# A change to a kernel

A Trainium2 kernel in Tile for eight cores. Each change is traced through the code before it is run; then its result is given, and at the end why.

## The inputs

From the reference program:

~~~python
D_MODEL = 1024
BATCH = 1
SEQ = 256
DEPTH = 2
CHUNK = 64
N_MIXERS = 2
N_HEADS = 16
HEAD_DIM = D_MODEL // N_HEADS
IDX_HEADS = 8
IDX_DIM = 64
TOPK_MAX = 256
Q_BLOCK = 128
ATTN_SPLITS = (D_MODEL, 2 * D_MODEL, 3 * D_MODEL,
               3 * D_MODEL + IDX_HEADS * IDX_DIM,
               3 * D_MODEL + IDX_HEADS * IDX_DIM + IDX_DIM)
ATTN_PROJ = 3 * D_MODEL + IDX_HEADS * IDX_DIM + IDX_DIM + IDX_HEADS
SSM_WIDTH = D_MODEL
SSM_GROUP = 16
SSM_GROUPS = SSM_WIDTH // SSM_GROUP
SSM_STATE = 64
SSM_GROUP_BLOCK = 16
D_FF = 2816
CONV_WIDTH = 3
EPS = 1e-6
kernel_name = 'hybrid_dsa_s5_convffn_adaln'
_drawn_inputs = setup_float32
def setup_float32(seed: int = 0) -> dict:
    key = jax.random.key(0)
    ks = jax.random.split(key, 24)
    f32 = jnp.float32
    n_attn = (DEPTH + 1) // 2
    n_ssm = DEPTH // 2
    G, P, GS = SSM_GROUPS, SSM_STATE, SSM_GROUP
    def nrm(k, shape, std):
        return std * jax.random.normal(k, shape, f32)
    lam_im_base = math.pi * jnp.arange(P, dtype=f32)
    return {
        'x': nrm(ks[0], (BATCH, SEQ, D_MODEL), 1.0),
        'c': nrm(ks[1], (BATCH, D_MODEL), 1.0),
        'mod_w': nrm(ks[2], (DEPTH, D_MODEL, 6 * D_MODEL), 0.5 * D_MODEL ** -0.5),
        'mod_b': nrm(ks[3], (DEPTH, 6 * D_MODEL), 0.02),
        'norm_mix_g': 1.0 + nrm(ks[4], (DEPTH, D_MODEL), 0.02),
        'norm_ffn_g': 1.0 + nrm(ks[5], (DEPTH, D_MODEL), 0.02),
        'attn_w_in': nrm(ks[6], (n_attn, D_MODEL, ATTN_PROJ), D_MODEL ** -0.5),
        'attn_w_out': nrm(ks[7], (n_attn, D_MODEL, D_MODEL), D_MODEL ** -0.5),
        'ssm_w_in': nrm(ks[8], (n_ssm, D_MODEL, SSM_WIDTH), D_MODEL ** -0.5),
        'ssm_lam_re': -0.5 + nrm(ks[9], (n_ssm, G, P), 0.01),
        'ssm_lam_im': lam_im_base + nrm(ks[10], (n_ssm, G, P), 0.01),
        'ssm_log_dt': jax.random.uniform(ks[11], (n_ssm, G), f32,
                                         minval=math.log(1e-3), maxval=math.log(1e-1)),
        'ssm_b_re': nrm(ks[12], (n_ssm, G, P, GS), (2.0 * GS) ** -0.5),
        'ssm_b_im': nrm(ks[13], (n_ssm, G, P, GS), (2.0 * GS) ** -0.5),
        'ssm_c_re': nrm(ks[14], (n_ssm, G, GS, P), 0.5),
        'ssm_c_im': nrm(ks[15], (n_ssm, G, GS, P), 0.5),
        'ssm_d': nrm(ks[16], (n_ssm, G, GS), 1.0),
        'ssm_w_glu': nrm(ks[17], (n_ssm, SSM_WIDTH, 2 * D_MODEL), SSM_WIDTH ** -0.5),
        'ffn_w_up': nrm(ks[18], (DEPTH, D_MODEL, 2 * D_FF), D_MODEL ** -0.5),
        'ffn_conv_w': nrm(ks[19], (DEPTH, CONV_WIDTH, 2 * D_FF), CONV_WIDTH ** -0.5),
        'ffn_conv_b': nrm(ks[20], (DEPTH, 2 * D_FF), 0.02),
        'ffn_w_down': nrm(ks[21], (DEPTH, D_FF, D_MODEL), D_FF ** -0.5),
        'final_g': 1.0 + nrm(ks[22], (D_MODEL,), 0.02),
    }
def setup_float32(seed=0):
    import zlib
    import numpy as np
    out = dict(_drawn_inputs(seed))
    spreads = {}
    factors = {'norm_mix_g': 2.717,
     'norm_ffn_g': 6.643,
     'ssm_lam_re': 200.0,
     'ffn_conv_b': 7.192,
     'final_g': 24.568,
     'ssm_lam_im': 64.0,
     'ssm_log_dt': 64.0,
     'ssm_b_re': 64.0,
     'ssm_b_im': 64.0,
     'ssm_c_re': 64.0,
     'ssm_c_im': 64.0}
    for name, (base, spread) in spreads.items():
        noise = np.random.default_rng([zlib.crc32(name.encode()), seed]).standard_normal(out[name].shape)
        drawn = base * np.exp(spread * noise) if base else spread * noise
        out[name] = __import__('jax').numpy.asarray(drawn.astype(out[name].dtype))
    for name, factor in factors.items():
        out[name] = (out[name] * factor).astype(out[name].dtype)
    return out
def setup_inputs():
    return {k: jnp.asarray(v).astype(jnp.bfloat16) for k, v in setup_float32(0).items()}
~~~

## The kernel

This version passes the check below. Parts that the changes do not touch are left out, as marked.

~~~python
import numpy as np
import ml_dtypes
from concourse import mybir, bass
BF = mybir.dt.bfloat16
F16 = mybir.dt.float16
F32 = mybir.dt.float32
ACT = mybir.ActivationFunctionType
ALU = mybir.AluOpType
AX = mybir.AxisListType
G8 = [list(range(8))]
ALLAX = ("core_a", "core_b", "hbm")
NEG = -1.0e30
EPS = 1e-6
LCH = 4
NCH = 64
def input_shard_spec():
    return {
        "x": (None, ALLAX, None),
        "c": (None, ALLAX),
        "mod_w": (None, ALLAX, None),
        "ssm_w_in": (None, None, ALLAX),
        "ssm_lam_re": (None, ALLAX, None),
# ... lines 23 to 31 left out
def _ap(t, off, dims):
    b = t[:]
    return bass.AP(b.tensor, b.offset + off, [list(b.ap[0])] + [list(d) for d in dims])
def kernel(tc, ins, outs):
    nc = tc.nc
    out = outs[0]
    V, S, T, P = nc.vector, nc.scalar, nc.tensor, nc.gpsimd
    SYNC = mybir.DependencyInfo(mybir.DependencyClass.Sync, mybir.DependencyReason.DATA)
# ... lines 40 to 66 left out
    NF = f32c.shape[1]
# ... lines 68 to 72 left out
    c_adm = nc.inline_tensor(adm, name="c_adm")
    c_f32 = nc.inline_tensor(f32c, name="c_f32")
    c_bf = nc.inline_tensor(bfc, name="c_bf")
    c_i16 = nc.inline_tensor(np.eye(128, dtype=np.float16), name="c_i16")
    from contextlib import ExitStack
    es = ExitStack()
    with es:
# ... lines 80 to 84 left out
        pp = es.enter_context(tc.psum_pool(name="pp", bufs=1))
        wk = es.enter_context(tc.sbuf_pool(name="wk", bufs=2))
        cnt = [0]
        def bank(dt=F32, pool=None):
            cnt[0] += 1
            n = 512 if dt == F32 else 1024
            return (pool or ps).tile([128, n], dt, name=f"bk{cnt[0]}", tag="bank")
        def banks2():
            cnt[0] += 1
            return p2.tile([128, 2, 512], F32, name=f"bb{cnt[0]}", tag="bank2")
        def sb(shape, dt, name, tag=None):
            return wp.tile(shape, dt, name=name, **({"tag": tag} if tag else {}))
        def after(a, b):
            tc.add_manual_dep(a.ins, b.ins.name, SYNC)
        paced = []
        def load(out, in_, pace=True):
            d = nc.sync.dma_start(out=out, in_=in_)
            if pace:
                if len(paced) >= 2:
                    after(d, paced[-2])
                paced.append(d)
            return d
        def exchange(*moves):
            with tc.collective(replica_groups=G8, shared_outs=[m[1] for m in moves], sems=len(moves)) as cc:
                incs = []
                for (kind, o, i, pat), sem in zip(moves, cc.sems):
                    incs.append(cc.remote_dma_broadcast_einops(o, i, remote_sem=sem, **{kind: pat}))
                for (kind, o, i, pat), sem, inc in zip(moves, cc.sems, incs):
                    cc.wait_inc(sem, inc, acquire=[o])
        AG = "R p f -> S p R f"
        A2A = "R P S F -> S P R F"
        jobs = []
        def pump(n):
            while n and jobs:
                try:
                    next(jobs[0])
                    n -= 1
                except StopIteration:
                    jobs.pop(0)
        def drain(j):
            if j in jobs:
                jobs.remove(j)
            for _ in j:
                pass
        wsrc = sb([128, 512], BF, "wsrc")
        V.memset(wsrc[:], 0.0)
        def warm(n):
            b = bank(pool=pp)
            for _ in range(n):
                T.matmul(b[:], wsrc[:, 0:128], wsrc[:], start=True, stop=True)
        cT = sb([128, 1], BF, "cT")
        nc.sync.dma_start(out=cT[:], in_=ins["c"].rearrange("a p -> p a"))
        mw = [sb([128, 8192], BF, f"mw{l}", f"big{l}") for l in range(2)]
        xo = sb([32, 1024], BF, "xo", "t2d")
        nc.scalar.dma_start(out=xo[:], in_=ins["x"][0])
        for i in range(2):
            nc.sync.dma_start(out=mw[0][:, 1024 * i:1024 * i + 1024], in_=ins["mod_w"][0][:, 1024 * i:1024 * i + 1024])
        bfk = sb([128, 256], BF, "bfk")
        nc.scalar.dma_start(out=bfk[:], in_=c_bf[:, :])
        rows = sb([128, 2, 128], BF, "rows")
        nc.scalar.dma_start(out=rows[0:96, 0, :], in_=ins["mod_b"].rearrange("l (k p) -> (l k) p", p=128))
        nc.scalar.dma_start(out=rows[0:16, 1, :], in_=ins["norm_mix_g"].rearrange("l (k p) -> (l k) p", p=128))
        f32k = sb([128, NF], F32, "f32k")
        nc.sync.dma_start(out=f32k[:], in_=c_f32[:, :])
        ldt = sb([128, 8], BF, "ldt")
        nc.sync.dma_start(out=ldt[:], in_=ins["ssm_log_dt"][0].partition_broadcast(128))
        lrow = sb([8, 4, 64], BF, "lrow")
        for i in range(2):
            nc.scalar.dma_start(out=lrow[:, i, :], in_=ins["ssm_lam_re"][0])
            nc.sync.dma_start(out=lrow[:, 2 + i, :], in_=ins["ssm_lam_im"][0])
        nc.sync.dma_start(out=rows[16:32, 1, :], in_=ins["norm_ffn_g"].rearrange("l (k p) -> (l k) p", p=128))
        nc.sync.dma_start(out=rows[32:40, 1, :], in_=ins["final_g"].rearrange("(k p) -> k p", p=128))
        widx = sb([128, 8, 584], BF, "widx", "dgs")
        awin = ins["attn_w_in"][0].rearrange("(k p) c -> p k c", p=128)
        nc.sync.dma_start(out=widx[:], in_=awin[:, :, 3072:3656])
        pid = nc.sync.partition_id()
        wqkv = sb([128, 3, 8, 128], BF, "wqkv", "wdn1")
        for i in (1, 2):
            load(wqkv[:, i], awin[:, :, bass.ds(pid * 128 + 1024 * i, 128)])
        admt = sb([32, 256], F32, "admt")
        nc.sync.dma_start(out=admt[:], in_=c_adm[bass.ds(pid, 1), :, :].rearrange("a p f -> (a p) f"))
        id16 = sb([128, 128], F16, "id16")
        nc.sync.dma_start(out=id16[:], in_=c_i16[:, :])
        bA = sb([128, 8, 16], BF, "bA")
        bB = sb([128, 8, 16], BF, "bB")
        bre = ins["ssm_b_re"][0].rearrange("g p c -> p g c")
        bim = ins["ssm_b_im"][0].rearrange("g p c -> p g c")
        nc.sync.dma_start(out=bA[0:64], in_=bre)
        nc.sync.dma_start(out=bA[64:128], in_=bim)
        nc.sync.dma_start(out=bB[0:64], in_=bim)
        nc.sync.dma_start(out=bB[64:128], in_=bre)
        for i in range(2):
            load(mw[0][:, 2048 + 2048 * i:4096 + 2048 * i], ins["mod_w"][0][:, 2048 + 2048 * i:4096 + 2048 * i])
        idb = bfk[:, 0:128]
        repb = bfk[0:32, 128:256]
        selm = f32k[:, 0:32]
        gmask = f32k[:, 32:40]
# ... lines 182 to 196 left out
        cwT = sb([128, 3, 16], F32, "cwT")
        V.memset(cwT[:].rearrange("p a b -> p (a b)"), 0.0)
        qz = sb([128, 8, 128], F16, "qz")
        V.memset(qz[:].rearrange("p a b -> p (a b)"), 0.0)
        S.preload_act_table_set("natural_log_exp_and_others")
        ce = sb([128, 1], F32, "ce")
        S.activation(ce[:], cT[:], ACT.Exp, scale=-1.0)
        cond = sb([128, 1], F32, "cond")
        V.tensor_scalar(ce[:], ce[:], 1.0, None, op0=ALU.add)
# ... lines 206 to 216 left out
        def mod_part(l, t0, t1, sp, pool=None):
            n = t1 - t0
            pm = bank(pool=pool)
            pv = pm[:, 0:2 * n].rearrange("p (t two) -> p t two", two=2)
            for t in range(n):
                T.matmul(pv[:, t, :], mw[l][:, (t0 + t) * 128:(t0 + t + 1) * 128], c2[:], start=True, stop=True)
            V.tensor_reduce(sp[:], pv, axis=AX.X, op=ALU.add)
        def mod_reduce(ev, n, l0):
            red = wk.tile([128, 96], F32, name=f"red{l0}", tag="red")
            V.tensor_reduce(red[:, 0:n], ev[:].rearrange("p r n -> p n r"), axis=AX.X, op=ALU.add)
            V.tensor_tensor(modT[:, l0:l0 + n], red[:, 0:n], rowsT[:, l0:l0 + n], op=ALU.add)
# ... lines 228 to 231 left out
        V.tensor_copy(xT[:].rearrange("p k t -> p (k t)"), xt_[:, 0:256])
        sp0 = sb([128, 16], F32, "sp0")
        mod_part(0, 0, 16, sp0)
        ev0 = sb([128, 8, 16], F32, "ev0")
        exchange(("repeat", ev0[:], sp0[:], AG))
        def bct(a, n=8):
            return a.unsqueeze(2).to_broadcast([128, n, 32])
        def bck(a, n=8):
            return a.unsqueeze(1).to_broadcast([128, n, 32])
        def rstd_of(x, tag, precise=False):
            sq = wk.tile([128, 8, 32], F32 if precise else BF, name=f"sq{tag}", tag="xa" if precise else "sq")
            S.activation(sq[:], x[:], ACT.Square)
            b = bank()
            if precise:
                s1 = wk.tile([128, 32], F32, name=f"s1{tag}", tag="ln")
# ... lines 247 to 251 left out
            ln = wk.tile([128, 32], F32, name=f"ln{tag}", tag="ln")
            S.activation(ln[:], b[:, 0:32], ACT.Ln, bias=epst[:])
            r = wk.tile([128, 32], F32, name=f"rs{tag}", tag="rs")
            S.activation(r[:], ln[:], ACT.Exp, scale=-0.5)
            if precise:
                q = wk.tile([128, 32], F32, name=f"rq{tag}", tag="rq")
# ... lines 258 to 269 left out
        NP_ = LCH + 1
        MAGIC = 12582912.0
        I2PI = float(np.float32(1.0 / (2 * np.pi)))
        TWOPI = 6.2831845
# ... lines 274 to 276 left out
        th = sb([128, 8], F32, "th")
        mag = sb([128, 8, NP_], F32, "mag")
        phi = sb([128, 8], F32, "phi")
        psi = sb([128, 8], F32, "psi")
        csp = sb([128, 2, 8 * NP_], F32, "csp")
        cang = [sb([128, 8 * NCH], F32, f"cang{a}", f"sd{a}") for a in range(2)]
        ang = [sb([128, 8 * NCH], F32, f"ang{a}", f"w{a + 1}") for a in range(2)]
        css = sb([128, 2, 8 * NCH], BF, "css")
# ... lines 285 to 290 left out
        BD = sb([128, LCH, 8, 16], BF, "BD")
        def frac(dst, src, n):
            V.tensor_scalar(n, src, MAGIC, MAGIC, op0=ALU.add, op1=ALU.subtract)
            V.tensor_tensor(dst, src, n, op=ALU.subtract)
        def trig():
# ... lines 296 to 308 left out
            yield
            nn = sb([128, 8], F32, "nn")
            V.tensor_scalar(nn[:], th[:], I2PI, MAGIC, op0=ALU.mult, op1=ALU.add)
            yield
            V.tensor_scalar(nn[:], nn[:], MAGIC, None, op0=ALU.subtract)
            yield
            V.scalar_tensor_tensor(th[:], nn[:], -6.28125, th[:], op0=ALU.mult, op1=ALU.add)
            yield
            c2_ = float(np.float32(2 * np.pi - 6.28125))
            V.scalar_tensor_tensor(th[:], nn[:], -c2_, th[:], op0=ALU.mult, op1=ALU.add)
            yield
            V.scalar_tensor_tensor(th[:], nn[:], -float(np.float32(2 * np.pi - 6.28125 - np.float64(c2_))), th[:], op0=ALU.mult, op1=ALU.add)
            yield
            V.tensor_scalar(phi[:], th[:], I2PI, None, op0=ALU.mult)
            yield
            V.tensor_scalar(th[:], phi[:], float(LCH), None, op0=ALU.mult)
            yield
            frac(psi[:], th[:], nn[:])
            yield
            for base, n, dst in ((phi, NP_, [csp[:, a, :] for a in range(2)]), (psi, NCH, [c[:] for c in cang])):
                w = 8 * n
                V.tensor_tensor(dst[1].rearrange("p (g k) -> p g k", g=8), base[:].unsqueeze(2).to_broadcast([128, 8, n]),
# ... lines 331 to 339 left out
        def b16(a):
            return a.unsqueeze(2).to_broadcast([128, 8, 16])
        def pairs(x):
            return x.rearrange("p (q b) c -> p q b c", b=2)
        bb = sb([128, 2, 8, 16], F32, "bb")
        Wf = sb([128, NP_, 8, 16], BF, "Wf")
        def ssm_prep():
# ... lines 347 to 361 left out
            t1 = sb([128, 8], F32, "t1")
# ... lines 363 to 392 left out
            w1 = sb([128, NP_, 8, 16], F32, "w1")
            w2 = sb([128, NP_, 8, 16], F32, "w2")
            def ozd(a, t):
                return _ap(Oz, (a * 8 * LCH + t) * 32, [[2 * LCH * 32, 4], [LCH * 32 + 16, 2], [1, 16]])
# ... lines 397 to 420 left out
            MT = sb([128, LCH, 8, 16], BF, "MT")
            mt1 = sb([128, LCH, 8, 16], F32, "mt1", "w1")
            mt2 = sb([128, LCH, 8, 16], F32, "mt2", "w2")
            for k in range(LCH):
                V.tensor_tensor(mt1[:, k], bb[:, 0], b16(pw_[:, 0, :, k]), op=ALU.mult)
                yield
                V.tensor_tensor(mt2[:, k], bb[:, 1], b16(pw_[:, 1, :, k]), op=ALU.mult)
# ... lines 428 to 472 left out
        j_trig = trig()
# ... lines 474 to 482 left out
        V.tensor_copy(hown[:, 0], h32[:])
        V.tensor_tensor(hown[:, 1], h32[:], hown[:, 0], op=ALU.subtract)
        kid = sb([128, 8, 2, 64], BF, "kid")
        P.tensor_copy(kid[:], widx[:, :, 512:576].unsqueeze(2).to_broadcast([128, 8, 2, 64]))
        pki = bank()
        pkv = pki[:, 0:64].rearrange("p (two t) -> p two t", two=2)
        pi = bank()
# ... lines 490 to 521 left out
        for a in range(2):
            V.tensor_scalar(selw[:, a, :], selm, wsel[:, a:a + 1], None, op0=ALU.mult)
        l_ = load(wqkv[:, 0], awin[:, :, bass.ds(pid * 128, 128)])
        after(l_, kv_)
        crow = sb([16, 352], BF, "crow")
        for h in range(2):
            nc.sync.dma_start(out=crow[6 * h:6 * h + 6, :], in_=ins["ffn_conv_w"].rearrange("l j c -> (l j) c")[:, bass.ds(pid * 352 + 2816 * h, 352)])
            nc.sync.dma_start(out=crow[12 + 2 * h:14 + 2 * h, :], in_=ins["ffn_conv_b"][:, bass.ds(pid * 352 + 2816 * h, 352)])
        crw = sb([128, 4, 64], BF, "crw")
# ... lines 531 to 536 left out
        distt = sb([64, 256], F16, "distt")
        for i in range(2):
            nc.sync.dma_start(out=distt[32 * i:32 * i + 32, :], in_=c_dist[bass.ds(pid * 32, 32), :])
        diagt = sb([64, 4, 128], F16, "diagt")
        nc.sync.dma_start(out=diagt[:], in_=c_diag[:, :, :])
        wout = sb([128, 8, 1024], BF, "wout", "wout")
        wo_ = ins["attn_w_out"][0].rearrange("(k p) c -> p k c", p=128)
        for i in range(4):
            load(wout[:, 2 * i:2 * i + 2], wo_[:, 2 * i:2 * i + 2])
        wup = [sb([128, 2, 8, 352], BF, f"wup{l}") for l in range(2)]
        wdn = [sb([128, 3, 1024], BF, f"wdn{l}", f"wdn{l}") for l in range(2)]
        def load_up(l):
            uw = ins["ffn_w_up"][l].rearrange("(k p) c -> p k c", p=128)
            for kh in range(2):
                for h in (1, 0):
                    load(wup[l][:, h, 4 * kh:4 * kh + 4, :], uw[:, 4 * kh:4 * kh + 4, bass.ds(pid * 352 + 2816 * h, 352)])
        def load_dn(l, gate):
            a = load(wdn[l][:, 0:2, :], ins["ffn_w_down"][l, 0:256, :].rearrange("(k p) c -> p k c", p=128))
            if gate is not None:
                after(a, gate)
            load(wdn[l][0:96, 2, :], ins["ffn_w_down"][l, 256:352, :])
        load_up(0)
        pump(10)
        rl = sb([128, 2, 256], F32, "rl", "t2c")
        pl_ = banks2()
# ... lines 562 to 572 left out
        kvs = sb([128, 3, 256], F16, "kvs")
# ... lines 574 to 585 left out
        pvt = bank(F16)
        for kt in range(2):
            T.transpose(pvt[:, 128 * kt:128 * kt + 128], vT[:, 128 * kt:128 * kt + 128], id16[:])
        S.copy(kvs[:, 1], pvt[:, 0:256])
        S.activation(kvs[:, 2], pq[:, 0:256], ACT.Copy, scale=0.125)
        sp1 = sb([128, 32], F32, "sp1")
        ev1 = sb([128, 8, 32], F32, "ev1")
        mod_part(0, 16, 48, sp1)
        kall_ = sb([128, 8, 256], F16, "kall_", "kall_")
        vall = sb([128, 8, 256], F16, "vall", "vall")
        qall = sb([128, 8, 32], F16, "qall")
        exchange(("repeat", kall_[:], kvs[:, 0], AG),
                 ("repeat", vall[:], kvs[:, 1], AG),
                 ("rearrange", qall[:], kvs[:, 2].rearrange("p (r t) -> p r t", r=8), A2A),
                 ("repeat", ev1[:], sp1[:], AG))
        NT = (128, 128, 96)
        cws = sb([128, 3, 2, 2], F32, "cws")
        def conv_rows():
            ct_ = bank(BF, pp)
            for i, n in enumerate(NT):
                T.transpose(ct_[0:n, 16 * i:16 * i + 16], crow[:, 128 * i:128 * i + n], idb[0:16, 0:16])
            V.tensor_copy(cwT[:, 0:2, :].rearrange("p a b -> p (a b)"), ct_[:, 0:32])
            yield
            V.tensor_copy(cwT[0:96, 2, :], ct_[0:96, 32:48])
            yield
            V.tensor_reduce(cws[:], cwT[:, :, 0:12].rearrange("p i (h l j) -> p i h l j", h=2, l=2), axis=AX.X, op=ALU.add)
            yield
        class Prep:
            def __init__(self, l):
                self.l = l
                self.dgs = sb([128, 3, 2, 3, 128], BF, f"dgs{l}", "dgs")
                self.zs = [[sb([128, 258], BF, f"zs{l}{i}{half}", f"zs{i}{half}") for half in range(2)] for i in range(3)]
                self.bias = sb([128, 3, 2], F32, f"fb{l}")
                self.shb = sb([128, 8], BF, f"shbf{l}")
                self.m = sb([128, 8], F32, f"mscf{l}")
            def taps(self):
                l = self.l
                for i, n in enumerate(NT):
                    for half in (1, 0):
                        for j in range(3):
                            S.activation(self.dgs[0:n, i, half, j, 0:n], idb[0:n, 0:n], ACT.Copy, scale=cwT[0:n, i, 6 * half + 3 * l + j:6 * half + 3 * l + j + 1])
                            yield
            def shift(self):
                l = self.l
                V.tensor_copy(self.shb[:], mv(l, 3))
                yield
                pbz = bank(pool=pp)
                for i, n in enumerate(NT):
                    for half in range(2):
                        c = 2 * i + half
                        for k in range(8):
                            T.matmul(pbz[0:n, c:c + 1], wup[l][:, half, k, 128 * i:128 * i + n], self.shb[:, k:k + 1], start=(k == 0), stop=(k == 7))
                for i, n in enumerate(NT):
                    pz2 = pbz[0:n, 2 * i:2 * i + 2]
                    for half in range(2):
                        V.tensor_scalar(self.zs[i][half][0:n, 0:2], pbz[0:n, 2 * i + half:2 * i + half + 1].to_broadcast([n, 2]), -1.0, None, op0=ALU.mult)
                        yield
                    V.tensor_tensor(self.bias[0:n, i, :], pz2, cws[0:n, i, :, l], op=ALU.mult)
                    yield
                for i, n in enumerate(NT):
                    V.tensor_tensor(self.bias[0:n, i, :], self.bias[0:n, i, :], cwT[0:n, i, 12 + l:16:2], op=ALU.add)
                    yield
            def scale(self):
                V.scalar_tensor_tensor(self.m[:], mv(self.l, 4), 1.0, gffn(self.l), op0=ALU.add, op1=ALU.mult)
        prep0 = Prep(0)
        j_taps = prep0.taps()
        j_conv = conv_rows()
# ... lines 653 to 658 left out
        pS = banks2()
        sv = [pS[:, t // 2, 256 * (t % 2):256 * (t % 2) + 256] for t in range(4)]
        for r in range(8):
            V.max(out=m8[:], in_=work[:])
            pump(1)
            if r == 2:
                drain(j_trig)
                S.preload_act_table_set("silu_and_others")
                S.activation(csp[:], csp[:], ACT.Sin, scale=TWOPI)
                for a in range(2):
                    S.activation(css[:, a, :], cang[a][:], ACT.Sin, scale=TWOPI)
                S.preload_act_table_set("natural_log_exp_and_others")
            if r == 3:
                drain(j_conv)
            V.match_replace(out=work[:], in_to_replace=m8[:], in_values=work[:], imm_value=-3.0e38)
            if r == 6:
                for _ in range(9):
                    next(j_taps)
# ... lines 677 to 680 left out
                for t in range(4):
                    T.matmul(sv[t], diagt[:, t, :], distt[:], start=(t % 2 == 0), stop=False, skip_group_check=True)
# ... lines 683 to 686 left out
        mb = sb([32, 256], BF, "mb")
        V.tensor_scalar(mb[:], work[:], -2.0e38, NEG, op0=ALU.is_gt, op1=ALU.mult)
        nmx = sb([128, 4], F32, "nmx")
        sums = sb([128, 4], F32, "sums")
        rs4 = sb([128, 4], F32, "rs4")
        pr = sb([128, 4, 256], F16, "pr", "t2a")
        dg = sb([128, 4, 128], F16, "dg")
        pT = sb([128, 4, 2, 128], F16, "pT", "t2b")
        osb = sb([128, 8, 32], F16, "osb")
        for t in range(4):
            T.matmul(sv[t], repb, mb[:], start=False, stop=(t % 2 == 1), skip_group_check=True)
        pop = banks2()
        po = pop[:, 0, :]
        py = pop[:, 1, :]
        def top(t):
            V.tensor_reduce(nmx[:, t:t + 1], sv[t], axis=AX.X, op=ALU.max, negate=True)
            S.activation(pr[:, t, :], sv[t], ACT.Exp, bias=nmx[:, t:t + 1], accum_out=sums[:, t:t + 1])
        def soft(t):
            V.reciprocal(rs4[:, t:t + 1], sums[:, t:t + 1])
            V.tensor_scalar(dg[:, t, :], id16[:], rs4[:, t:t + 1], None, op0=ALU.mult)
        def flip(t):
            pt = bank()
            for kt in range(2):
                T.matmul(pt[:, 128 * kt:128 * kt + 128], pr[:, t, 128 * kt:128 * kt + 128], dg[:, t, :], start=True, stop=True)
            (S.copy if t % 2 else V.tensor_copy)(pT[:, t].rearrange("p a c -> p (a c)"), pt[:, 0:256])
        def pvalue(t):
            for h in range(4):
                pr_, a = 2 * t + h // 2, h % 2
                for kt in range(2):
                    T.matmul(po[64 * a:64 * a + 64, 32 * pr_:32 * pr_ + 32],
                             vall[:, pr_, 128 * kt + 64 * a:128 * kt + 64 * a + 64],
                             pT[:, t, kt, 32 * h:32 * h + 32], start=(kt == 0), stop=(kt == 1))
            (V.tensor_copy if t % 2 else S.copy)(osb[:, 2 * t:2 * t + 2, :].rearrange("p a t -> p (a t)"), po[:, 64 * t:64 * t + 64])
        def proj(t):
            for k in (2 * t, 2 * t + 1):
                for m in range(8):
                    T.matmul(py[:, 32 * m:32 * m + 32], wout[:, k, 128 * m:128 * m + 128], osb[:, k, :],
                             start=(k == 0 and m == 0), stop=(k == 7 and m == 7), skip_group_check=True)
        for t in range(7):
            if t == 0:
# ... lines 727 to 740 left out
        def residual(x, y, gate, tag):
            t = wk.tile([128, 8, 32], F32, name=f"rt{tag}", tag="rest")
            V.tensor_tensor(t[:], y, bct(gate), op=ALU.mult)
            xn = sb([128, 8, 32], F32, f"x{tag}")
            V.tensor_tensor(xn[:], t[:], x[:], op=ALU.add)
            return xn
        x1 = residual(xT, py[:, 0:256].rearrange("p (m t) -> p m t", m=8), mv(0, 2), "r1")
        def norm_exchange(x, m, tag, extra=(), mid=None):
            xm = sb([128, 8, 32], BF, f"xm{tag}", "xm")
            g = V.tensor_tensor(xm[:], x[:], bct(m[:]), op=ALU.mult)
            r = rstd_of(x, tag)
            if mid:
                mid(g)
            hall = sb([128, 8, 256], BF, f"hall{tag}", {"f0": "vall", "s": "hall0", "f1": "kall_"}[tag])
            rall = sb([128, 8, 32], F32, f"rall{tag}", "rall")
            exchange(("repeat", hall[:], xm[:].rearrange("p k t -> p (k t)"), AG), ("repeat", rall[:], r[:], AG), *extra)
            return hall[:].rearrange("p r (k t) -> p r k t", k=8), rall[:].rearrange("p r t -> p (r t)")
        def ffn(x, l, prep, gate2, tag, mid=None, before=None, late=None):
            hv, ra = norm_exchange(x, prep.m, f"f{tag}", (), mid)
            S.preload_act_table_set("silu_and_others")
            before()
            acts = sb([128, 3, 256], BF, f"act{tag}", "acts")
            pd = [banks2() for _ in range(2)]
            pdv = lambda m_: pd[m_ // 4][:, (m_ // 2) % 2, 256 * (m_ % 2):256 * (m_ % 2) + 256]
            def up(i, half):
                n = NT[i]
                pz = bank()
                for k in range(8):
                    T.matmul(pz[0:n, 0:256], wup[l][:, half, k, 128 * i:128 * i + n], hv[:, :, k, :], start=(k == 0), stop=(k == 7))
                V.tensor_tensor(prep.zs[i][half][0:n, 2:258], pz[0:n, 0:256], ra[0:n], op=ALU.mult)
                pump(1)
            def conv(i, half):
                n = NT[i]
                pc = bank()
                for j in range(3):
                    T.matmul(pc[0:n, 0:256], prep.dgs[0:n, i, half, j, 0:n], prep.zs[i][half][0:n, j:j + 256], start=(j == 0), stop=(j == 2))
                return pc
            def glu(i, pcs):
                n = NT[i]
                sg = wk.tile([128, 256], F32, name=f"sg{tag}{i}", tag="sg")
                S.activation(sg[0:n], pcs[0][0:n, 0:256], ACT.Silu, bias=prep.bias[0:n, i, 1:2])
                V.scalar_tensor_tensor(acts[0:n, i, :], pcs[1][0:n, 0:256], prep.bias[0:n, i, 0:1], sg[0:n], op0=ALU.add, op1=ALU.mult)
            def down(i):
                n = NT[i]
                for m_ in range(8):
                    T.matmul(pdv(m_), wdn[l][0:n, i, 128 * m_:128 * m_ + 128], acts[0:n, i, :],
                             start=(i == 0 and m_ % 2 == 0), stop=(i == 2), skip_group_check=True)
            for i in range(3):
                up(i, 1)
                up(i, 0)
                if i:
                    glu(i - 1, (conv(i - 1, 1), conv(i - 1, 0)))
                if i == 2:
                    down(0)
            glu(2, (conv(2, 1), conv(2, 0)))
            if late:
                late()
            down(1)
            down(2)
            S.preload_act_table_set("natural_log_exp_and_others")
            sd = [sb([128, 8, 4, 32], BF, f"sd{tag}{h}", f"sd{h}") for h in range(2)]
            rv = [sb([128, 8, 4, 32], BF, f"rv{tag}{h}", f"rv{h}") for h in range(2)]
            for m_ in range(8):
                src = pdv(m_).rearrange("p (r t) -> p r t", r=8)
                dst = sd[m_ // 4][:, :, m_ % 4, :]
                if m_ % 2:
                    S.activation(dst, src, ACT.Copy, scale=gate2[:, m_:m_ + 1])
                else:
                    V.tensor_scalar(dst, src, gate2[:, m_:m_ + 1], None, op0=ALU.mult)
            exchange(*[("rearrange", rv[h][:].rearrange("p r m t -> p r (m t)"), sd[h][:].rearrange("p r m t -> p r (m t)"), A2A) for h in range(2)])
            return rv
        def gather_sum(rv, x, tag):
            xn = sb([128, 8, 32], F32, f"xr{tag}")
            for h in range(2):
                pa = bank()
                for r in range(8):
                    T.matmul(pa[:, 0:128], idb, rv[h][:, r].rearrange("p m t -> p (m t)"), start=(r == 0), stop=(r == 7))
                V.tensor_tensor(xn[:, 4 * h:4 * h + 4, :], pa[:, 0:128].rearrange("p (m t) -> p m t", m=4), x[:, 4 * h:4 * h + 4, :], op=ALU.add)
            return xn
        wssm = sb([128, 8, 128], BF, "wssm")
        ev2 = sb([128, 8, 48], F32, "ev2")
        sp2 = sb([128, 48], F32, "sp2")
        wglu = []
        wgl = ins["ssm_w_glu"][0].rearrange("(k p) c -> p k c", p=128)
        def mid0(g):
            load_dn(0, g)
            for i in range(3):
                load(mw[1][:, 2048 * i:2048 * i + 2048], ins["mod_w"][1][:, 2048 * i:2048 * i + 2048])
            load(wssm[:], ins["ssm_w_in"][0].rearrange("(k p) c -> p k c", p=128))
        drain(j_taps)
        def before0():
            drain(prep0.shift())
            warm(7)
            pump(8)
        def late0():
            mod_part(1, 0, 48, sp2, pp)
            exchange(("repeat", ev2[:], sp2[:], AG))
            for h in range(2):
                wglu.append(sb([128, 8, 1024], BF, f"wglu{h}", f"big{h}"))
                for i in range(4):
                    load(wglu[h][:, 2 * i:2 * i + 2], wgl[:, 2 * i:2 * i + 2, 1024 * h:1024 * h + 1024])
            load_up(1)
            load_dn(1, None)
# ... lines 844 to 876 left out
        def state_in(hf):
            px = banks2()
            for b in range(2):
                for a in range(2):
                    for gg in range(2):
                        g = 4 * hf + 2 * b + gg
                        q = 32 * (g // 2)
                        for s_ in range(LCH):
                            T.matmul(px[:, b, 128 * a + 64 * gg:128 * a + 64 * gg + 64], Mz[q:q + 32, gg, LCH - 1 - s_, 64 * a:64 * a + 128], usb[q:q + 32, s_, :],
                                     start=(s_ == 0), stop=(s_ == LCH - 1))
            return px
        def scan(hf, px):
            cl = slice(256 * hf, 256 * hf + 256)
            xa = wk.tile([128, 256], BF, name=f"xa{hf}", tag="xab")
            xb = wk.tile([128, 256], BF, name=f"xb{hf}", tag="xbb")
            gs = wk.tile([128, 256], BF, name=f"gs{hf}", tag="gs")
            v2 = lambda x: x.rearrange("p (b f) -> p b f", b=2)
            V.tensor_tensor(v2(xa[:]), px[:, :, 0:128], v2(cosT[:, cl]), op=ALU.mult)
            V.tensor_tensor(v2(xb[:]), px[:, :, 128:256], v2(ssin[:, cl]), op=ALU.mult)
            V.tensor_tensor(xa[:], xa[:], xb[:], op=ALU.add)
            V.tensor_tensor_scan(gs[:], rL[:].rearrange("p g j -> p (g j)")[:, cl], xa[:], 0.0, op0=ALU.mult, op1=ALU.add)
            V.tensor_tensor(gcs[:, 0, 4 * hf:4 * hf + 4].rearrange("p g j -> p (g j)"), gs[:], cosT[:, cl], op=ALU.mult)
            V.tensor_tensor(gcs[:, 1, 4 * hf:4 * hf + 4].rearrange("p g j -> p (g j)"), gs[:], sinT[:, cl], op=ALU.mult)
# ... lines 900 to 916 left out
        for hf in range(2):
# ... lines 918 to 923 left out
            tg = wk.tile([128, 4, 32], F32, name=f"tg{hf}", tag="tg")
# ... lines 925 to 930 left out
        def before1():
            drain(prep1.shift())
            warm(7)
        rv1 = ffn(x3, 1, prep1, mv(1, 5), "1", before=before1)
# ... lines 935 to 937 left out
        sq = wk.tile([128, 8, 32], BF, name="sqfin", tag="sq")
# ... lines 939 to 956 left out
~~~

## The check

Each version is built for the chip and then run in the instruction-level simulator with its race detector on. The run must end, and the outputs must be finite and agree with the reference within bounds. A version can fail by a data race, a semaphore race, a deadlock, NaN or inf, wrong values, a read of memory that it has not written, or a refusal by the build. The simulator fills memory that was never written with NaN and refuses most reads of bytes that still belong to an earlier tile. Tile gives a tile its slot at its first write; tiles of one tag take their slots in the order in which the code first writes them, while other ready work may be reordered; a deadlock over slots is found when the kernel is built.

## Change 1, to the kernel above

~~~diff
--- before.py
+++ after.py
@@ -137,44 +137,29 @@
         mw = [sb([128, 8192], BF, f"mw{l}", f"big{l}") for l in range(2)]
         xo = sb([32, 1024], BF, "xo", "t2d")
         nc.scalar.dma_start(out=xo[:], in_=ins["x"][0])
+        S.preload_act_table_set("natural_log_exp_and_others")
         for i in range(2):
             nc.sync.dma_start(out=mw[0][:, 1024 * i:1024 * i + 1024], in_=ins["mod_w"][0][:, 1024 * i:1024 * i + 1024])
         bfk = sb([128, 256], BF, "bfk")
-        nc.scalar.dma_start(out=bfk[:], in_=c_bf[:, :])
+        nc.sync.dma_start(out=bfk[:], in_=c_bf[:, :])
         rows = sb([128, 2, 128], BF, "rows")
-        nc.scalar.dma_start(out=rows[0:96, 0, :], in_=ins["mod_b"].rearrange("l (k p) -> (l k) p", p=128))
-        nc.scalar.dma_start(out=rows[0:16, 1, :], in_=ins["norm_mix_g"].rearrange("l (k p) -> (l k) p", p=128))
+        nc.sync.dma_start(out=rows[0:96, 0, :], in_=ins["mod_b"].rearrange("l (k p) -> (l k) p", p=128))
+        nc.sync.dma_start(out=rows[0:16, 1, :], in_=ins["norm_mix_g"].rearrange("l (k p) -> (l k) p", p=128))
         f32k = sb([128, NF], F32, "f32k")
         nc.sync.dma_start(out=f32k[:], in_=c_f32[:, :])
         ldt = sb([128, 8], BF, "ldt")
         nc.sync.dma_start(out=ldt[:], in_=ins["ssm_log_dt"][0].partition_broadcast(128))
         lrow = sb([8, 4, 64], BF, "lrow")
         for i in range(2):
-            nc.scalar.dma_start(out=lrow[:, i, :], in_=ins["ssm_lam_re"][0])
+            nc.sync.dma_start(out=lrow[:, i, :], in_=ins["ssm_lam_re"][0])
             nc.sync.dma_start(out=lrow[:, 2 + i, :], in_=ins["ssm_lam_im"][0])
         nc.sync.dma_start(out=rows[16:32, 1, :], in_=ins["norm_ffn_g"].rearrange("l (k p) -> (l k) p", p=128))
         nc.sync.dma_start(out=rows[32:40, 1, :], in_=ins["final_g"].rearrange("(k p) -> k p", p=128))
         widx = sb([128, 8, 584], BF, "widx", "dgs")
         awin = ins["attn_w_in"][0].rearrange("(k p) c -> p k c", p=128)
-        nc.sync.dma_start(out=widx[:], in_=awin[:, :, 3072:3656])
+        nc.sync.dma_start(out=widx[:, 0:4], in_=awin[:, 0:4, 3072:3656])
         pid = nc.sync.partition_id()
         wqkv = sb([128, 3, 8, 128], BF, "wqkv", "wdn1")
-        for i in (1, 2):
-            load(wqkv[:, i], awin[:, :, bass.ds(pid * 128 + 1024 * i, 128)])
-        admt = sb([32, 256], F32, "admt")
-        nc.sync.dma_start(out=admt[:], in_=c_adm[bass.ds(pid, 1), :, :].rearrange("a p f -> (a p) f"))
-        id16 = sb([128, 128], F16, "id16")
-        nc.sync.dma_start(out=id16[:], in_=c_i16[:, :])
-        bA = sb([128, 8, 16], BF, "bA")
-        bB = sb([128, 8, 16], BF, "bB")
-        bre = ins["ssm_b_re"][0].rearrange("g p c -> p g c")
-        bim = ins["ssm_b_im"][0].rearrange("g p c -> p g c")
-        nc.sync.dma_start(out=bA[0:64], in_=bre)
-        nc.sync.dma_start(out=bA[64:128], in_=bim)
-        nc.sync.dma_start(out=bB[0:64], in_=bim)
-        nc.sync.dma_start(out=bB[64:128], in_=bre)
-        for i in range(2):
-            load(mw[0][:, 2048 + 2048 * i:4096 + 2048 * i], ins["mod_w"][0][:, 2048 + 2048 * i:4096 + 2048 * i])
         idb = bfk[:, 0:128]
         repb = bfk[0:32, 128:256]
         selm = f32k[:, 0:32]
@@ -198,7 +183,6 @@
         V.memset(cwT[:].rearrange("p a b -> p (a b)"), 0.0)
         qz = sb([128, 8, 128], F16, "qz")
         V.memset(qz[:].rearrange("p a b -> p (a b)"), 0.0)
-        S.preload_act_table_set("natural_log_exp_and_others")
         ce = sb([128, 1], F32, "ce")
         S.activation(ce[:], cT[:], ACT.Exp, scale=-1.0)
         cond = sb([128, 1], F32, "cond")
@@ -214,13 +198,15 @@
         gffn = lambda l: rowsT[:, 112 + 8 * l:120 + 8 * l]
         gfin = rowsT[:, 128:136]
         mv = lambda l, i: modT[:, 48 * l + 8 * i:48 * l + 8 * i + 8]
-        def mod_part(l, t0, t1, sp, pool=None):
+        def mod_mm(l, t0, t1, pool=None):
             n = t1 - t0
             pm = bank(pool=pool)
             pv = pm[:, 0:2 * n].rearrange("p (t two) -> p t two", two=2)
             for t in range(n):
                 T.matmul(pv[:, t, :], mw[l][:, (t0 + t) * 128:(t0 + t + 1) * 128], c2[:], start=True, stop=True)
-            V.tensor_reduce(sp[:], pv, axis=AX.X, op=ALU.add)
+            return pv
+        def mod_red(sp, pv):
+            return V.tensor_reduce(sp[:], pv, axis=AX.X, op=ALU.add)
         def mod_reduce(ev, n, l0):
             red = wk.tile([128, 96], F32, name=f"red{l0}", tag="red")
             V.tensor_reduce(red[:, 0:n], ev[:].rearrange("p r n -> p n r"), axis=AX.X, op=ALU.add)
@@ -231,7 +217,23 @@
             T.transpose(xt_[:, 32 * k:32 * k + 32], xo[:, k * 128:(k + 1) * 128], idb[0:32, 0:32])
         V.tensor_copy(xT[:].rearrange("p k t -> p (k t)"), xt_[:, 0:256])
         sp0 = sb([128, 16], F32, "sp0")
-        mod_part(0, 0, 16, sp0)
+        g0 = mod_red(sp0, mod_mm(0, 0, 16))
+        l_ = nc.sync.dma_start(out=widx[:, 4:8], in_=awin[:, 4:8, 3072:3656])
+        after(l_, g0)
+        for i in (1, 2):
+            load(wqkv[:, i], awin[:, :, bass.ds(pid * 128 + 1024 * i, 128)])
+        admt = sb([32, 256], F32, "admt")
+        nc.sync.dma_start(out=admt[:], in_=c_adm[bass.ds(pid, 1), :, :].rearrange("a p f -> (a p) f"))
+        id16 = sb([128, 128], F16, "id16")
+        nc.sync.dma_start(out=id16[:], in_=c_i16[:, :])
+        bA = sb([128, 8, 16], BF, "bA")
+        bB = sb([128, 8, 16], BF, "bB")
+        bre = ins["ssm_b_re"][0].rearrange("g p c -> p g c")
+        bim = ins["ssm_b_im"][0].rearrange("g p c -> p g c")
+        nc.sync.dma_start(out=bA[0:64], in_=bre)
+        nc.sync.dma_start(out=bA[64:128], in_=bim)
+        nc.sync.dma_start(out=bB[0:64], in_=bim)
+        nc.sync.dma_start(out=bB[64:128], in_=bre)
         ev0 = sb([128, 8, 16], F32, "ev0")
         exchange(("repeat", ev0[:], sp0[:], AG))
         def bct(a, n=8):
@@ -308,23 +310,16 @@
             S.activation(mag[:], mag[:], ACT.Exp)
             yield
             nn = sb([128, 8], F32, "nn")
-            V.tensor_scalar(nn[:], th[:], I2PI, MAGIC, op0=ALU.mult, op1=ALU.add)
-            yield
-            V.tensor_scalar(nn[:], nn[:], MAGIC, None, op0=ALU.subtract)
-            yield
-            V.scalar_tensor_tensor(th[:], nn[:], -6.28125, th[:], op0=ALU.mult, op1=ALU.add)
-            yield
+            P.tensor_scalar(nn[:], th[:], I2PI, MAGIC, op0=ALU.mult, op1=ALU.add)
+            P.tensor_scalar(nn[:], nn[:], MAGIC, None, op0=ALU.subtract)
+            P.scalar_tensor_tensor(th[:], nn[:], -6.28125, th[:], op0=ALU.mult, op1=ALU.add)
             c2_ = float(np.float32(2 * np.pi - 6.28125))
-            V.scalar_tensor_tensor(th[:], nn[:], -c2_, th[:], op0=ALU.mult, op1=ALU.add)
-            yield
-            V.scalar_tensor_tensor(th[:], nn[:], -float(np.float32(2 * np.pi - 6.28125 - np.float64(c2_))), th[:], op0=ALU.mult, op1=ALU.add)
-            yield
-            V.tensor_scalar(phi[:], th[:], I2PI, None, op0=ALU.mult)
-            yield
-            V.tensor_scalar(th[:], phi[:], float(LCH), None, op0=ALU.mult)
-            yield
-            frac(psi[:], th[:], nn[:])
-            yield
+            P.scalar_tensor_tensor(th[:], nn[:], -c2_, th[:], op0=ALU.mult, op1=ALU.add)
+            P.scalar_tensor_tensor(th[:], nn[:], -float(np.float32(2 * np.pi - 6.28125 - np.float64(c2_))), th[:], op0=ALU.mult, op1=ALU.add)
+            P.tensor_scalar(phi[:], th[:], I2PI, None, op0=ALU.mult)
+            P.tensor_scalar(th[:], phi[:], float(LCH), None, op0=ALU.mult)
+            P.tensor_scalar(nn[:], th[:], MAGIC, MAGIC, op0=ALU.add, op1=ALU.subtract)
+            P.tensor_tensor(psi[:], th[:], nn[:], op=ALU.subtract)
             for base, n, dst in ((phi, NP_, [csp[:, a, :] for a in range(2)]), (psi, NCH, [c[:] for c in cang])):
                 w = 8 * n
                 V.tensor_tensor(dst[1].rearrange("p (g k) -> p g k", g=8), base[:].unsqueeze(2).to_broadcast([128, 8, n]),
@@ -419,8 +414,8 @@
             V.tensor_tensor(bb[:, 1], bb[:, 1], u2[:], op=ALU.subtract)
             yield
             MT = sb([128, LCH, 8, 16], BF, "MT")
-            mt1 = sb([128, LCH, 8, 16], F32, "mt1", "w1")
-            mt2 = sb([128, LCH, 8, 16], F32, "mt2", "w2")
+            mt1 = sb([128, LCH, 8, 16], F32, "mt1", "t2c")
+            mt2 = sb([128, LCH, 8, 16], F32, "mt2", "kid")
             for k in range(LCH):
                 V.tensor_tensor(mt1[:, k], bb[:, 0], b16(pw_[:, 0, :, k]), op=ALU.mult)
                 yield
@@ -482,7 +477,7 @@
         hown = sb([128, 2, 8, 32], F16, "hown")
         V.tensor_copy(hown[:, 0], h32[:])
         V.tensor_tensor(hown[:, 1], h32[:], hown[:, 0], op=ALU.subtract)
-        kid = sb([128, 8, 2, 64], BF, "kid")
+        kid = sb([128, 8, 2, 64], BF, "kid", "kid")
         P.tensor_copy(kid[:], widx[:, :, 512:576].unsqueeze(2).to_broadcast([128, 8, 2, 64]))
         pki = bank()
         pkv = pki[:, 0:64].rearrange("p (two t) -> p two t", two=2)
@@ -523,6 +518,8 @@
             V.tensor_scalar(selw[:, a, :], selm, wsel[:, a:a + 1], None, op0=ALU.mult)
         l_ = load(wqkv[:, 0], awin[:, :, bass.ds(pid * 128, 128)])
         after(l_, kv_)
+        for i in range(4):
+            load(mw[0][:, 2048 + 1024 * i:3072 + 1024 * i], ins["mod_w"][0][:, 2048 + 1024 * i:3072 + 1024 * i])
         crow = sb([16, 352], BF, "crow")
         for h in range(2):
             nc.sync.dma_start(out=crow[6 * h:6 * h + 6, :], in_=ins["ffn_conv_w"].rearrange("l j c -> (l j) c")[:, bass.ds(pid * 352 + 2816 * h, 352)])
@@ -541,8 +538,6 @@
         nc.sync.dma_start(out=diagt[:], in_=c_diag[:, :, :])
         wout = sb([128, 8, 1024], BF, "wout", "wout")
         wo_ = ins["attn_w_out"][0].rearrange("(k p) c -> p k c", p=128)
-        for i in range(4):
-            load(wout[:, 2 * i:2 * i + 2], wo_[:, 2 * i:2 * i + 2])
         wup = [sb([128, 2, 8, 352], BF, f"wup{l}") for l in range(2)]
         wdn = [sb([128, 3, 1024], BF, f"wdn{l}", f"wdn{l}") for l in range(2)]
         def load_up(l):
@@ -555,9 +550,9 @@
             if gate is not None:
                 after(a, gate)
             load(wdn[l][0:96, 2, :], ins["ffn_w_down"][l, 256:352, :])
-        load_up(0)
-        pump(10)
+        pump(20)
         rl = sb([128, 2, 256], F32, "rl", "t2c")
+        warm(3)
         pl_ = banks2()
         pl = [pl_[:, a, :] for a in range(2)]
         for a in range(2):
@@ -586,18 +581,29 @@
         pvt = bank(F16)
         for kt in range(2):
             T.transpose(pvt[:, 128 * kt:128 * kt + 128], vT[:, 128 * kt:128 * kt + 128], id16[:])
-        S.copy(kvs[:, 1], pvt[:, 0:256])
+        vg = S.copy(kvs[:, 1], pvt[:, 0:256])
         S.activation(kvs[:, 2], pq[:, 0:256], ACT.Copy, scale=0.125)
+        drain(j_trig)
+        S.preload_act_table_set("silu_and_others")
+        S.activation(csp[:], csp[:], ACT.Sin, scale=TWOPI)
+        for a in range(2):
+            S.activation(css[:, a, :], cang[a][:], ACT.Sin, scale=TWOPI)
+        S.preload_act_table_set("natural_log_exp_and_others")
         sp1 = sb([128, 32], F32, "sp1")
         ev1 = sb([128, 8, 32], F32, "ev1")
-        mod_part(0, 16, 48, sp1)
+        pvb = mod_mm(0, 16, 48)
         kall_ = sb([128, 8, 256], F16, "kall_", "kall_")
         vall = sb([128, 8, 256], F16, "vall", "vall")
         qall = sb([128, 8, 32], F16, "qall")
         exchange(("repeat", kall_[:], kvs[:, 0], AG),
                  ("repeat", vall[:], kvs[:, 1], AG),
                  ("rearrange", qall[:], kvs[:, 2].rearrange("p (r t) -> p r t", r=8), A2A),
-                 ("repeat", ev1[:], sp1[:], AG))
+                 )
+        for i in range(4):
+            l_ = load(wout[:, 2 * i:2 * i + 2], wo_[:, 2 * i:2 * i + 2])
+            if i == 0:
+                after(l_, vg)
+        load_up(0)
         NT = (128, 128, 96)
         cws = sb([128, 3, 2, 2], F32, "cws")
         def conv_rows():
@@ -623,7 +629,11 @@
                 for i, n in enumerate(NT):
                     for half in (1, 0):
                         for j in range(3):
-                            S.activation(self.dgs[0:n, i, half, j, 0:n], idb[0:n, 0:n], ACT.Copy, scale=cwT[0:n, i, 6 * half + 3 * l + j:6 * half + 3 * l + j + 1])
+                            c_ = cwT[0:n, i, 6 * half + 3 * l + j:6 * half + 3 * l + j + 1]
+                            if l == 0:
+                                P.tensor_scalar(self.dgs[0:n, i, half, j, 0:n], idb[0:n, 0:n], c_, None, op0=ALU.mult)
+                            else:
+                                S.activation(self.dgs[0:n, i, half, j, 0:n], idb[0:n, 0:n], ACT.Copy, scale=c_)
                             yield
             def shift(self):
                 l = self.l
@@ -656,71 +666,64 @@
         m8 = sb([32, 8], F32, "m8")
         qzv = qz[:].rearrange("p (a b) c -> p a b c", b=2)
         qav = qall[:].rearrange("p (a b) t -> p a b t", b=2)
-        pS = banks2()
-        sv = [pS[:, t // 2, 256 * (t % 2):256 * (t % 2) + 256] for t in range(4)]
+        pS = [banks2() for _ in range(2)]
+        sv = [pS[t // 2][:, t % 2, 0:256] for t in range(4)]
         for r in range(8):
             V.max(out=m8[:], in_=work[:])
             pump(1)
+            if r == 3:
+                drain(j_taps)
             if r == 2:
-                drain(j_trig)
-                S.preload_act_table_set("silu_and_others")
-                S.activation(csp[:], csp[:], ACT.Sin, scale=TWOPI)
-                for a in range(2):
-                    S.activation(css[:, a, :], cang[a][:], ACT.Sin, scale=TWOPI)
-                S.preload_act_table_set("natural_log_exp_and_others")
-            if r == 3:
-                drain(j_conv)
+                mod_red(sp1, pvb)
+                exchange(("repeat", ev1[:], sp1[:], AG))
             V.match_replace(out=work[:], in_to_replace=m8[:], in_values=work[:], imm_value=-3.0e38)
             if r == 6:
-                for _ in range(9):
-                    next(j_taps)
                 for b in range(2):
                     for a in range(2):
                         c0 = 32 * (2 * b + a)
                         S.copy(qzv[64 * a:64 * a + 64, :, b, c0:c0 + 32], qav[64 * a:64 * a + 64, :, b, :])
                 for t in range(4):
-                    T.matmul(sv[t], diagt[:, t, :], distt[:], start=(t % 2 == 0), stop=False, skip_group_check=True)
+                    T.matmul(sv[t], diagt[:, t, :], distt[:], start=True, stop=False, skip_group_check=True)
                     for j in range(2):
                         T.matmul(sv[t], qz[:, 2 * t + j, :], kall_[:, 2 * t + j, :], start=False, stop=False, skip_group_check=True)
             else:
                 pump(1)
         mb = sb([32, 256], BF, "mb")
         V.tensor_scalar(mb[:], work[:], -2.0e38, NEG, op0=ALU.is_gt, op1=ALU.mult)
-        nmx = sb([128, 4], F32, "nmx")
-        sums = sb([128, 4], F32, "sums")
-        rs4 = sb([128, 4], F32, "rs4")
-        pr = sb([128, 4, 256], F16, "pr", "t2a")
-        dg = sb([128, 4, 128], F16, "dg")
-        pT = sb([128, 4, 2, 128], F16, "pT", "t2b")
-        osb = sb([128, 8, 32], F16, "osb")
+        nmx = [sb([128, 1], F32, f"nmx{t}") for t in range(4)]
+        sums = [sb([128, 1], F32, f"sums{t}") for t in range(4)]
+        rs4 = [sb([128, 1], F32, f"rs4{t}") for t in range(4)]
+        pr = [sb([128, 256], F16, f"pr{t}") for t in range(4)]
+        dg = [sb([128, 128], F16, f"dg{t}") for t in range(4)]
+        pT = [sb([128, 2, 128], F16, f"pT{t}") for t in range(4)]
+        osb = [sb([128, 2, 32], F16, f"osb{t}") for t in range(4)]
         for t in range(4):
-            T.matmul(sv[t], repb, mb[:], start=False, stop=(t % 2 == 1), skip_group_check=True)
-        pop = banks2()
-        po = pop[:, 0, :]
-        py = pop[:, 1, :]
+            T.matmul(sv[t], repb, mb[:], start=False, stop=True, skip_group_check=True)
+        po = bank()
+        py = bank()
         def top(t):
-            V.tensor_reduce(nmx[:, t:t + 1], sv[t], axis=AX.X, op=ALU.max, negate=True)
-            S.activation(pr[:, t, :], sv[t], ACT.Exp, bias=nmx[:, t:t + 1], accum_out=sums[:, t:t + 1])
+            V.tensor_reduce(nmx[t][:], sv[t], axis=AX.X, op=ALU.max, negate=True)
+            S.activation(pr[t][:], sv[t], ACT.Exp, bias=nmx[t][:], accum_out=sums[t][:])
         def soft(t):
-            V.reciprocal(rs4[:, t:t + 1], sums[:, t:t + 1])
-            V.tensor_scalar(dg[:, t, :], id16[:], rs4[:, t:t + 1], None, op0=ALU.mult)
+            V.reciprocal(rs4[t][:], sums[t][:])
+            V.tensor_scalar(dg[t][:], id16[:], rs4[t][:], None, op0=ALU.mult)
         def flip(t):
             pt = bank()
             for kt in range(2):
-                T.matmul(pt[:, 128 * kt:128 * kt + 128], pr[:, t, 128 * kt:128 * kt + 128], dg[:, t, :], start=True, stop=True)
-            (S.copy if t % 2 else V.tensor_copy)(pT[:, t].rearrange("p a c -> p (a c)"), pt[:, 0:256])
+                T.matmul(pt[:, 128 * kt:128 * kt + 128], pr[t][:, 128 * kt:128 * kt + 128], dg[t][:], start=True, stop=True)
+            (S.copy if t % 2 else V.tensor_copy)(pT[t][:].rearrange("p a c -> p (a c)"), pt[:, 0:256])
         def pvalue(t):
             for h in range(4):
                 pr_, a = 2 * t + h // 2, h % 2
                 for kt in range(2):
                     T.matmul(po[64 * a:64 * a + 64, 32 * pr_:32 * pr_ + 32],
                              vall[:, pr_, 128 * kt + 64 * a:128 * kt + 64 * a + 64],
-                             pT[:, t, kt, 32 * h:32 * h + 32], start=(kt == 0), stop=(kt == 1))
-            (V.tensor_copy if t % 2 else S.copy)(osb[:, 2 * t:2 * t + 2, :].rearrange("p a t -> p (a t)"), po[:, 64 * t:64 * t + 64])
+                             pT[t][:, kt, 32 * h:32 * h + 32], start=(kt == 0), stop=(kt == 1))
+            (V.tensor_copy if t % 2 else S.copy)(osb[t][:].rearrange("p a t -> p (a t)"), po[:, 64 * t:64 * t + 64])
         def proj(t):
             for k in (2 * t, 2 * t + 1):
                 for m in range(8):
-                    T.matmul(py[:, 32 * m:32 * m + 32], wout[:, k, 128 * m:128 * m + 128], osb[:, k, :],
+                    T.matmul(py[:, 32 * m:32 * m + 32], wout[:, k, 128 * m:128 * m + 128], osb[k // 2][:, k % 2, :],
                              start=(k == 0 and m == 0), stop=(k == 7 and m == 7), skip_group_check=True)
         for t in range(7):
             if t == 0:
@@ -827,13 +830,12 @@
             for i in range(3):
                 load(mw[1][:, 2048 * i:2048 * i + 2048], ins["mod_w"][1][:, 2048 * i:2048 * i + 2048])
             load(wssm[:], ins["ssm_w_in"][0].rearrange("(k p) c -> p k c", p=128))
-        drain(j_taps)
         def before0():
             drain(prep0.shift())
-            warm(7)
+            warm(2)
             pump(8)
         def late0():
-            mod_part(1, 0, 48, sp2, pp)
+            mod_red(sp2, mod_mm(1, 0, 48, pp))
             exchange(("repeat", ev2[:], sp2[:], AG))
             for h in range(2):
                 wglu.append(sb([128, 8, 1024], BF, f"wglu{h}", f"big{h}"))
@@ -930,7 +932,7 @@
         S.preload_act_table_set("natural_log_exp_and_others")
         def before1():
             drain(prep1.shift())
-            warm(7)
+            warm(2)
         rv1 = ffn(x3, 1, prep1, mv(1, 5), "1", before=before1)
         x4 = gather_sum(rv1, x3, "1")
         xg = sb([128, 8, 32], BF, "xg")
~~~

### Trace

1. Hunks in diff order.
   - Start loads: `bfk`, `rows`, `lrow` go to the sync queue; the table preload moves up; `widx` loads only `0:4`; `wqkv`, `admt`, `id16`, `bA`, `bB` move down; the tail load of `mw[0]` goes.
   - `mod_part` splits into `mod_mm` and `mod_red`; `widx[:, 4:8]` loads after `g0`.
   - `trig`: nine ops go to `P`, eight yields vanish.
   - `mt1` takes tag `t2c`, `mt2` and `kid` take tag `kid`.
   - `mw[0]` tail comes after `wqkv[:, 0]`; `wout` and `load_up(0)` come after the exchange; `pump(20)`, `warm(3)`.
   - The `Sin` block moves before the exchange; `ev1` gets its own exchange at `r == 2`.
   - Taps of layer 0 go to `P`; `drain(j_conv)` goes, `drain(j_taps)` comes to `r == 3`.
   - `pS` becomes two pairs of banks; attention tiles are split per `t`; `po`, `py` come from `bank()`; `warm(2)`.

2. Start loads. Do the two `widx` halves cover what is read? Rows `0:4` and `4:8` of eight, columns 3072:3656, which is 584 wide. The first reader printed is `P.tensor_copy(kid[:], widx[:, :, 512:576]...)`, after both in the code. Closed by `widx[:, 4:8]`.

3. Can `after(l_, g0)` lock the sync queue? `g0` needs `mw[0]` columns 0:2048 and `c2`, which comes from `cT`. `for i in range(2)` loads 0:1024 and 1024:2048 ahead of `l_`, and `cT` earlier still. The loads that now stand behind `l_` feed later work, and `mod_mm(0, 0, 16)` touches none of them. Whether a hidden line between 182 and 231 names `id16` or `bA` cannot be seen; printed uses come later.

4. Tail of `mw[0]`: `2048 + 1024 * i` for i = 0, 1, 3 gives 2048:3072, 3072:4096, 5120:6144. `mod_mm(0, 16, 48)` reads 16·128 = 2048 to 48·128 = 6144. All of it is written earlier in the code.

5. Is any wait circular in the new load order? The first `wout` load waits for `vg`, an `S.copy` of `pvt`, which comes from `vT` and `id16`; neither needs `wout`. The first reader of `wout` is `proj`, and of `wup[0]` the `shift` inside `before0`; both follow their loads.

6. `trig` on GpSimd. `th`, `nn`, `phi`, `psi` are SBUF tiles, so the rule that GpSimd cannot touch PSUM is kept. Consecutive ops read each other's output; the Trainium skill's GPSIMD page warns that the eight cores are not ordered across partitions by program order. Here every op reads the partitions it writes, the same 16 per core, and the tiles are tracked, so semaphores are made. `frac` is reproduced: add and subtract `MAGIC`, then `th - nn` into `psi`. The operand forms (two immediates, or an immediate with two tensors) match those used on `V`; no page refuses them on GpSimd.

7. Does `pump(20)` run past `trig` into work that reads `csp` before `Sin`? Eight yields went, so `trig` is shorter while ten more steps are pumped. The body of `trig` and the lines that fill `jobs` are partly left out. If the next job were `ssm_prep` already, its first steps could read angles. The printed lines do not show such an entry; open, a real risk. `drain(j_trig)` stands before the `Sin` activations, so `Sin` itself reads finished angles.

8. Tags. `mt1` is 4·8·16·4 = 2048 bytes, `rl` 2·256·4 = 2048. `kid` is 8·2·64·2 = 2048, `mt2` 2048. No slot grows. `kid` is written early and read by the key products; `mt2` comes late in `ssm_prep`. `rl` is written after `pump(20)`, and `mt1` sits deep in `ssm_prep`, so `rl` should come first. Separating `mt1` from `w1` removes a wait only.

9. Space: `pr` and `pT` leave `t2a`, `t2b`: 4·512 + 4·512 = 4096 bytes, as before, plus small column tiles. The full total cannot be formed from the printed lines.

10. `drain(j_conv)` is gone. Who writes `cwT` and `cws` before the taps? `cwT` was zeroed, so early taps would be finite zeros; `cws` would be unwritten for `shift`. Steps pumped in the loop before `drain(j_taps)`: r = 0 two, r = 1 two, r = 2 two, r = 3 one, seven in all. `conv_rows` yields three times, so it finishes by r = 1 if it heads `jobs`; `trig` is already drained. Its place in `jobs` is in lines left out. If it stands behind `ssm_prep`, the taps are wrong; if it heads the list, the seven steps close it. Open.

11. Taps on `P`: `c_` is an F32 column of `cwT`, input `idb[0:n, 0:n]`, output `dgs`, all in SBUF, n = 128, 128, 96. The slot `dgs` belonged to `widx`, whose reads end before the exchange. Eighteen taps all run at r = 3, so dropping the later `drain(j_taps)` and the nine `next` calls loses none.

12. `ev1`: `pvb` holds one `bank` slot until `mod_red(sp1, pvb)` at r = 2. Then the exchange sends `sp1`, written just before. The earlier exchange has three moves, and `sems=len(moves)` follows. Layer-0 gates read through `mv(0, 2)` come later; the `mod_reduce` for `ev1` is hidden.

13. Scores: `sv[t]` is `pS[t // 2][:, t % 2, 0:256]`, t = 0 bank 0 of the first pair, t = 3 bank 1 of the second. Each has its own bank, so `start=True` for each clears no other group's bits; the skill's PSUM page says a first matmul clears its whole bank over the quadrants written. The mask matmul closes each with `stop=True`. The two pairs match the two that `pd` takes later, after the scores are consumed.

14. Could `po`, `py` and four `pt` tiles starve the `bank` tag? `po` and `py` stay live, each `pt` is released by its copy to `pT[t]`, and `pvb` was released at r = 2. With a third slot the `pt` tiles rotate. The depth of `ps` is hidden, but `glu` is handed two `pc` tiles after an `up` tile, so more than two is plausible. `py` groups still set start at k = 0, m = 0 only.

15. Split tiles: `pr[t]`, `dg[t]`, `pT[t][:, kt, ...]`, `osb[k // 2][:, k % 2, :]`. For k = 0, 3, 7 the last gives tile 0 row 0, tile 1 row 1, tile 3 row 1, matching the copy of `po[:, 64 * t:64 * t + 64]`. Shapes agree.

16. Weighing: no printed line yields a certain fault. The riskiest access is the taps' read of `cwT` without `drain(j_conv)`; the seven pumped steps against three yields cover it if that job comes first. Next is `pump(20)` overrunning `trig`. The forecast is a pass, with wrong values the likeliest alternative.

Verdict before the run: it passes the check (chance of passing: 62 in 100).

### Result

The version was refused by the build.

~~~text
ValueError: I-397: Engine Pool is invalid for TensorScalarPtr instruction. Must be DVE. A scalar_tensor_tensor runs only on the Vector engine (DVE), and the compiler refuses the program. Use nc.vector.scalar_tensor_tensor
~~~

## Trying a fix

The message names a TensorScalarPtr on engine Pool and says that a scalar_tensor_tensor runs only on the Vector engine. The printed calls of that form on `P` are three, all in `trig`: `th` plus `nn` times -6.28125, then times `-c2_`, then times the last remainder of 2 pi. The change turned each from `V` to `P`; step 6 let them pass because no page refused the form. The operands are sound SBUF tiles, so only the engine has to change. A repair must keep the three steps in their order. Putting just these calls back on `V` does that, and leaves the other six moved operations on `P`. The layer 0 taps are also on `P`, but they are `tensor_scalar` with a pointer scalar, not the form that the message's explanation names.

~~~diff
--- before.py
+++ after.py
@@ -313,8 +313,8 @@
             P.tensor_scalar(nn[:], th[:], I2PI, MAGIC, op0=ALU.mult, op1=ALU.add)
             P.tensor_scalar(nn[:], nn[:], MAGIC, None, op0=ALU.subtract)
-            P.scalar_tensor_tensor(th[:], nn[:], -6.28125, th[:], op0=ALU.mult, op1=ALU.add)
+            V.scalar_tensor_tensor(th[:], nn[:], -6.28125, th[:], op0=ALU.mult, op1=ALU.add)
             c2_ = float(np.float32(2 * np.pi - 6.28125))
-            P.scalar_tensor_tensor(th[:], nn[:], -c2_, th[:], op0=ALU.mult, op1=ALU.add)
-            P.scalar_tensor_tensor(th[:], nn[:], -float(np.float32(2 * np.pi - 6.28125 - np.float64(c2_))), th[:], op0=ALU.mult, op1=ALU.add)
+            V.scalar_tensor_tensor(th[:], nn[:], -c2_, th[:], op0=ALU.mult, op1=ALU.add)
+            V.scalar_tensor_tensor(th[:], nn[:], -float(np.float32(2 * np.pi - 6.28125 - np.float64(c2_))), th[:], op0=ALU.mult, op1=ALU.add)
             P.tensor_scalar(phi[:], th[:], I2PI, None, op0=ALU.mult)
             P.tensor_scalar(th[:], phi[:], float(LCH), None, op0=ALU.mult)
~~~

No printed scalar_tensor_tensor is left on `P`, so this refusal should go. The chain now crosses from `P` to `V` and back through `nn` and `th`, which are tracked tiles, so each crossing gets its semaphore and no cycle arises. No space is added. The first fault may hide others: the pointer scalar of the taps on `P`, the place of `conv_rows` in `jobs`, or a slot wait. A pass is somewhat likelier than not. Chance of passing: 66 in 100.

The patched version passed the check.

The run confirms that `V` cures the refusal, though not on a chip, where the patched version was not run; it does not settle the left-out order of `jobs`. The patch cures the fault and keeps the rest of the change. It gives up three of the nine moved ops, which return to `V`, and adds crossings between `P` and `V`. No other printed place needs the same mend.

## Why change 1 failed

The deciding rule comes from the build's message: a `scalar_tensor_tensor` is a Vector engine instruction and may not stand on GpSimd, whatever its operands. Which of the three calls raised the refusal is not named; all three break the rule. Before the change they stood as `V.scalar_tensor_tensor`, and that choice of engine is what protected them.

On a chip. The build refuses this version, so no program exists and nothing reaches a chip.

The trace in hindsight. Step 6 went wrong. It reached the lines and closed them with "no page refuses them on GpSimd", taking silence as permission, and with forms that "match those used on `V`", which says nothing about `P`. It judged the operands and never the operator itself. Every other `scalar_tensor_tensor` printed in the kernel is on `V`; that should at least have left the step open and the chance lower.

Step 11 checked the new `P.tensor_scalar` taps only for memory. They do pass: the patched version keeps them, pointer scalar included. Step 11 also says all eighteen taps run at r = 3, which holds only if nothing pumps `j_taps` earlier; that was not shown. The open risks of steps 7 and 10 stand unchanged in the patched version, so neither was a fault under this check.

Step 16 was false as well: it says that no printed line yields a certain fault, while three printed lines of the diff do. It ranked the risks of steps 10 and 7 first, and it named wrong values as the likeliest alternative to a pass, where the build refused the kernel.

To carry over. When a change moves instructions from `V` to `P`, check each operator, and not only its operands' memory, for whether GpSimd may run it: a `scalar_tensor_tensor` may not, while plain `tensor_scalar` and `tensor_tensor` passed here.
